# A change to a kernel

A Trainium2 kernel in Tile. Each change is traced through the code before it is run; then its result is given, and at the end why.

## The inputs

From the reference program:

~~~python
D_MODEL = 1024
BATCH = 1
SEQ = 1024
DEPTH = 1
CHUNK = 128
SG_HEADS = 8
SG_WIDTH = D_MODEL
SG_HEAD_DIM = SG_WIDTH // SG_HEADS
CV_WIDTH = D_MODEL
CV_K = 31
FFN_DIM = 2816
FFN_K = 3
EPS = 1e-6
IN_COLS = 2 * SG_WIDTH + 2 * CV_WIDTH + 2 * D_MODEL
kernel_name = "hybrid_gmlp_conformer_convffn_encoder"
_drawn_inputs = setup_inputs
def setup_inputs(seed: int = 0) -> dict:
    key = jax.random.key(seed)
    ks = jax.random.split(key, 20)
    f32 = jnp.float32
    L, D = DEPTH, D_MODEL
    def nrm(k, shape, scale):
        return jax.random.normal(k, shape, f32) * scale
    return {
        "x": jax.random.normal(ks[0], (BATCH, SEQ, D), f32),
        "norm1_g": 1.0 + nrm(ks[1], (L, D), 0.02),
        "w_in": nrm(ks[2], (L, D, IN_COLS), D ** -0.5),
        "sg_ln_g": 1.0 + nrm(ks[3], (L, SG_WIDTH), 0.02),
        "sg_ln_b": nrm(ks[4], (L, SG_WIDTH), 0.02),
        "sg_w": nrm(ks[5], (L, SG_HEADS, CHUNK, CHUNK), CHUNK ** -0.5),
        "sg_b": 1.0 + nrm(ks[6], (L, SG_HEADS, CHUNK), 0.1),
        "w_a_out": nrm(ks[7], (L, SG_WIDTH, D), SG_WIDTH ** -0.5),
        "cv_dw_w": nrm(ks[8], (L, CV_K, CV_WIDTH), CV_K ** -0.5),
        "cv_dw_b": nrm(ks[9], (L, CV_WIDTH), 0.02),
        "cv_ln_g": 1.0 + nrm(ks[10], (L, CV_WIDTH), 0.02),
        "cv_ln_b": nrm(ks[11], (L, CV_WIDTH), 0.02),
        "w_b_out": nrm(ks[12], (L, CV_WIDTH, D), CV_WIDTH ** -0.5),
        "w_o": nrm(ks[13], (L, D, D), D ** -0.5),
        "norm2_g": 1.0 + nrm(ks[14], (L, D), 0.02),
        "w_up": nrm(ks[15], (L, D, 2 * FFN_DIM), D ** -0.5),
        "ffn_dw_w": nrm(ks[16], (L, FFN_K, FFN_DIM), FFN_K ** -0.5),
        "ffn_dw_b": nrm(ks[17], (L, FFN_DIM), 0.02),
        "w_down": nrm(ks[18], (L, FFN_DIM, D), FFN_DIM ** -0.5),
        "final_g": 1.0 + nrm(ks[19], (D,), 0.02),
    }
def setup_inputs(seed=0):
    import zlib
    import numpy as np
    out = dict(_drawn_inputs(seed))
    spreads = {}
    factors = {'norm1_g': 3.482,
     'sg_ln_g': 8.0,
     'sg_ln_b': 8.0,
     'cv_dw_b': 18.937,
     'cv_ln_g': 62.352,
     'cv_ln_b': 64.0,
     'norm2_g': 12.288,
     'ffn_dw_b': 16.894,
     'final_g': 8.047,
     'sg_b': 3.819}
    for name, (base, spread) in spreads.items():
        noise = np.random.default_rng([zlib.crc32(name.encode()), seed]).standard_normal(out[name].shape)
        drawn = base * np.exp(spread * noise) if base else spread * noise
        out[name] = __import__('jax').numpy.asarray(drawn.astype(out[name].dtype))
    for name, factor in factors.items():
        out[name] = (out[name] * factor).astype(out[name].dtype)
    return out
~~~

## The kernel

This version passes the check below.

~~~python
from collections import deque
from contextlib import ExitStack
import concourse.bass as bass
import concourse.tile as tile
from concourse import mybir
from concourse.masks import make_identity
from concourse._compat import with_exitstack
F32 = mybir.dt.float32
F32R = mybir.dt.float32r
AF = mybir.ActivationFunctionType
ALU = mybir.AluOpType
PSUM = bass.MemoryType.PSUM
DRAM = bass.MemoryType.DRAM
P = 128
D = 1024
S = 1024
KT = 8
HALF = 512
NF = 22
TAPS = 31
PAD = 15
EPS = 1e-6
GROUPS = [list(range(0, 7)), list(range(7, 14)), list(range(14, 22))]
V_N1, V_CW, V_CB, V_CG, V_CBB = 0, 8, 256, 264, 272
V_N2, V_FG, V_FW, V_FB, V_SG, V_SB = 280, 288, 296, 362, 384, 392
NVEC = 400
STEP = 9.8
@with_exitstack
def encoder_block(ctx, tc, xT, w_in, w_v, w_a, w_b, w_o, w_up, w_down, sgT, sgb, vec, out):
    nc = tc.nc
    V, A, PE, SP = nc.vector, nc.scalar, nc.tensor, nc.sync
    ctx.enter_context(tc.manual_schedule(engines={mybir.EngineType.PE}))
    cp = ctx.enter_context(tc.tile_pool(name="cp", bufs=1))
    ap_ = ctx.enter_context(tc.tile_pool(name="ap", bufs=16))
    wp = ctx.enter_context(tc.tile_pool(name="wp", bufs=3))
    sp_ = ctx.enter_context(tc.tile_pool(name="sp", bufs=15))
    pp = ctx.enter_context(tc.tile_pool(name="pp", bufs=4, space=PSUM))
    dp = ctx.enter_context(tc.tile_pool(name="dp", bufs=1, space=DRAM))
    counter = [0]
    def nm(s):
        counter[0] += 1
        return f"{s}{counter[0]}"
    def abig(shape, dt=F32R):
        return ap_.tile(shape, dt, tag="a8", name=nm("a"))
    def sm(shape=(P, S), dt=F32):
        return sp_.tile(list(shape), dt, tag="s4", name=nm("s"))
    def bank2():
        return pp.tile([P, 2, HALF], F32, tag="ps", name=nm("ps"))
    vt = cp.tile([P, NVEC], F32, name="vt")
    ident = cp.tile([P, P], F32, name="ident")
    ones = cp.tile([P, P], F32, name="ones")
    eps = cp.tile([P, 1], F32, name="eps")
    csum = cp.tile([P, S], F32, name="csum")
    def vec_ap(base, i):
        return vt[:, base + i : base + i + 1]
    def split(dst_hi, dst_lo, src):
        A.copy(dst_hi, src)
        V.tensor_tensor(dst_lo, src, dst_hi.bitcast(F32), op=ALU.subtract)
    class Weights:
        def __init__(self):
            self.todo = deque()
            self.ready = deque()
        def add(self, src, shape, pool=None):
            self.todo.append((src, shape, pool))
        def fetch(self):
            if not self.todo:
                return
            src, shape, pool = self.todo.popleft()
            raw = sm(shape)
            SP.dma_start(raw, src)
            full = [shape[0], 2] + list(shape[1:])
            if pool is None:
                w = wp.tile(full, F32R, tag="w8", name=nm("w"))
            else:
                w = abig(full)
            split(w[:, 0], w[:, 1], raw)
            self.ready.append(w)
        def get(self, ahead=2):
            while len(self.ready) < ahead + 1 and self.todo:
                self.fetch()
            return self.ready.popleft()
    W = Weights()
    bg = deque()
    soon = deque()
    def pump(budget):
        while bg and budget > 0:
            cost, fn = bg.popleft()
            fn()
            budget -= cost
    def mm_half(ps, w, rhs, half, ks, first=True, last=True):
        n = len(ks)
        for i, k in enumerate(ks):
            for hw, hx in ((0, 0), (0, 1), (1, 0)):
                PE.matmul(
                    ps[:, half],
                    w[:, hw, k],
                    rhs(k, hx, half),
                    start=first and i == 0 and (hw, hx) == (0, 0),
                    stop=last and i == n - 1 and hw == 1,
                )
    def mm_both(ps, w, rhs, ks):
        n = len(ks)
        for i, k in enumerate(ks):
            if soon and i in (3, 7):
                soon.popleft()()
            for hw, hx in ((0, 0), (0, 1), (1, 0)):
                for half in range(2):
                    PE.matmul(
                        ps[:, half],
                        w[:, hw, k],
                        rhs(k, hx, half),
                        start=i == 0 and (hw, hx) == (0, 0),
                        stop=i == n - 1 and hw == 1,
                    )
    K8 = list(range(KT))
    def by_pair(tiles):
        return lambda k, h, half: tiles[half][k // 2][:, k % 2, h]
    def by_k(tiles):
        return lambda k, h, half: tiles[k][:, h, half * HALF : (half + 1) * HALF]
    def rstd_tok(ssum, dst):
        n = dst.shape[1]
        ps = bank2()
        for q in range(n):
            PE.matmul(ps[:, 0, q : q + 1], ssum[:, q * P : (q + 1) * P], ones[:, 0:1], start=True, stop=True)
        A.activation(dst, ps[:, 0, 0:n], AF.Sqrt, bias=eps, scale=1.0 / D)
        V.reciprocal(dst, dst)
    def rstd_bc(r):
        n = r.shape[1]
        ps = bank2()
        for q in range(n):
            PE.matmul(
                ps[:, q // 4, (q % 4) * P : (q % 4 + 1) * P],
                r[:, q : q + 1].to_broadcast([P, P]),
                ident,
                start=True,
                stop=True,
            )
        return ps.rearrange("p a b -> p (a b)")[:, 0 : n * P]
    def rtile(n):
        return cp.tile([P, n], F32, tag=f"r{n}", name=nm("r"), bufs=3)
    A.dma_start(vt, vec)
    make_identity(nc, ident)
    nc.gpsimd.memset(ones, 1.0)
    nc.gpsimd.memset(eps, EPS)
    WT = [P, KT, P]
    def win(kind, j):
        return w_in[{"u": 0, "a": 8, "g": 16, "ga": 24, "gb": 32}[kind] + j]
    order = [("a", 0), ("g", 0), ("a", 1), ("g", 1), ("a", 2), ("g", 2), ("a", 3), ("g", 3)]
    order += [("v", i) for i in range(8)]
    gates = [("ga", i) for i in range(8)] + [("gb", i) for i in range(8)]
    gi = iter(gates)
    for j in range(4, 8):
        order += [("a", j), ("g", j), next(gi), next(gi)]
    order += list(gi)
    order += [("u", i) for i in range(8)]
    for i, (kind, j) in enumerate(order):
        if kind == "v":
            W.add(w_v[j], [P, 2, HALF])
        else:
            W.add(win(kind, j), WT, "a" if i == 3 else None)
    for j in range(KT):
        W.add(w_a[j], WT)
    for j in range(KT):
        W.add(w_b[j], WT)
    for j in range(KT):
        W.add(w_o[j], WT, "a" if j >= 4 else None)
    for j in range(NF):
        W.add(w_up[j], WT)
        W.add(w_up[NF + j], WT)
        for g, ks in enumerate(GROUPS):
            if j == min(ks[-1] + 1, NF - 1):
                for jj in range(KT):
                    pool = "a" if g == 2 and jj >= 3 else None
                    W.add(w_down[jj, :, ks[0] : ks[-1] + 1], [P, len(ks), P], pool)
    NS = 3
    pss = [bank2() for _ in range(NS)]
    ws = []
    xs, xg = [], []
    ssum = csum
    for k in range(KT):
        if k < NS:
            W.fetch()
            ws.append(W.ready.popleft())
        x = sm()
        SP.dma_start(x, xT[k * P : (k + 1) * P])
        g = abig([P, 2, S])
        A.activation(g[:, 0], x, AF.Copy, scale=vec_ap(V_N1, k))
        V.scalar_tensor_tensor(
            g[:, 1], x, vec_ap(V_N1, k), g[:, 0].bitcast(F32), op0=ALU.mult, op1=ALU.subtract
        )
        xs.append(x)
        xg.append(g)
        q = sm()
        A.activation(q, x, AF.Square)
        if k == 0:
            V.tensor_copy(ssum, q)
        else:
            V.tensor_tensor(ssum, ssum, q, op=ALU.add)
    warm = rtile(1)
    A.activation(warm, eps, AF.Sqrt)
    W.fetch()
    x_rhs = lambda k, h, half: xg[k][:, h, half * HALF : (half + 1) * HALF]
    def start_mm(k, c):
        for hw, hx in ((0, 0), (0, 1), (1, 0)):
            for half in range(2):
                PE.matmul(
                    pss[c][:, half],
                    ws[c][:, hw, k],
                    x_rhs(k, hx, half),
                    start=k == 0 and (hw, hx) == (0, 0),
                    stop=k == KT - 1 and hw == 1,
                )
    rs = sm()
    r1 = rtile(8)
    nT = [None] * KT
    for k in range(KT):
        for c in range(NS):
            start_mm(k, c)
            if (k, c) == (4, 1):
                rstd_tok(ssum, r1)
            if (k, c) == (5, 0):
                A.copy(rs, rstd_bc(r1))
    for k in range(KT):
        V.scalar_tensor_tensor(xs[k], xs[k], vec_ap(V_N1, k), rs, op0=ALU.mult, op1=ALU.mult)
        n = abig([P, 2, S])
        split(n[:, 0], n[:, 1], xs[k])
        nT[k] = n
    n_rhs = by_k(nT)
    conv_d = dp.tile([KT, P, S], F32, name="conv_d")
    pend_a = {}
    def evac_a(ps, j, scale=None):
        t = sp_.tile([P, S + 2 * PAD], F32, tag="s4", name=nm("hb"))
        pend_a[j] = (ps, t)
        V.memset(t[:, 0:PAD], 0.0)
        V.memset(t[:, PAD + S :], 0.0)
        if scale is not None:
            V.tensor_tensor(t[:, PAD : PAD + S], ps.rearrange("p a b -> p (a b)"), scale, op=ALU.mult)
            pend_a[j] = (t[:, PAD : PAD + S], t)
    def evac_g(ps, j, scale=None):
        sg = sm()
        pg = ps.rearrange("p a b -> p (a b)")
        if scale is not None:
            V.tensor_tensor(sg, pg, scale, op=ALU.mult)
            pg = sg
        A.activation(sg, pg, AF.Sigmoid)
        psa, t = pend_a.pop(j)
        if scale is None and len(psa.shape) == 3:
            psa = psa.rearrange("p a b -> p (a b)")
        V.tensor_tensor(t[:, PAD : PAD + S], psa, sg, op=ALU.mult)
        box = {}
        def first():
            box[0], box[1] = sm(), sm()
            A.activation(box[0], t[:, 0:S], AF.Identity, bias=vec_ap(V_CB, j), scale=vec_ap(V_CW, j))
            A.activation(box[1], t[:, 1 : 1 + S], AF.Copy, scale=vec_ap(V_CW, 8 + j))
        def tap(k):
            def run():
                V.scalar_tensor_tensor(
                    box[k % 2], t[:, k : k + S], vec_ap(V_CW, k * 8 + j), box[k % 2], op0=ALU.mult, op1=ALU.add
                )
            return run
        def last():
            V.tensor_tensor(box[0], box[0], box[1], op=ALU.add)
            if j == 0:
                V.tensor_copy(csum, box[0])
            else:
                V.tensor_tensor(csum, csum, box[0], op=ALU.add)
            A.dma_start(conv_d[j], box[0])
        bg.append((0.0, first))
        for k in range(2, TAPS):
            bg.append((1.2, tap(k)))
        bg.append((2.3, last))
    cT = [None] * KT
    def conv_norm():
        mus = {}
        def mean():
            ps = bank2()
            for h in range(2):
                PE.matmul(ps[:, h], ones, csum[:, h * HALF : (h + 1) * HALF], start=True, stop=True)
            mu = sm()
            A.activation(mu, ps.rearrange("p a b -> p (a b)"), AF.Copy, scale=1.0 / D)
            mus["mu"] = mu
            bg.extend((2.3, dev(j)) for j in range(KT))
            bg.append((0.0, lambda: soon.append(var)))
        def load(j):
            mus[j] = sm()
            SP.dma_start(mus[j], conv_d[j])
        def add(j):
            q = mus.pop(("q", j))
            if j == 0:
                V.tensor_copy(csum, q)
            else:
                V.tensor_tensor(csum, csum, q, op=ALU.add)
        def dev(j):
            def run():
                if j == 0:
                    load(0)
                if j < KT - 1:
                    load(j + 1)
                t = mus.pop(j)
                V.tensor_tensor(t, t, mus["mu"], op=ALU.subtract)
                A.dma_start(conv_d[j], t)
                q = mus["q", j] = sm()
                A.activation(q, t, AF.Square)
                if j > 0:
                    add(j - 1)
                if j == KT - 1:
                    add(j)
            return run
        def var():
            mus["r"] = rtile(8)
            rstd_tok(csum, mus["r"])
            soon.append(var2)
        def var2():
            t = sm()
            A.copy(t, rstd_bc(mus["r"]))
            mus["r"] = t
            bg.extend((2.3, fin(j)) for j in range(KT))
        def low(j):
            c, t = mus.pop(("c", j))
            V.tensor_tensor(c[:, 1], t, c[:, 0].bitcast(F32), op=ALU.subtract)
            cT[j] = c
        def fin(j):
            def run():
                if j == 0:
                    load(0)
                if j < KT - 1:
                    load(j + 1)
                t = mus.pop(j)
                V.tensor_tensor(t, t, mus["r"], op=ALU.mult)
                A.activation(t, t, AF.Silu, bias=vec_ap(V_CBB, j), scale=vec_ap(V_CG, j))
                c = abig([P, 2, S])
                A.copy(c[:, 0], t)
                mus["c", j] = c, t
                if j > 0:
                    low(j - 1)
                if j == KT - 1:
                    low(j)
            return run
        soon.append(mean)
    v_d = dp.tile([S, D], F32, name="v_d")
    vst = cp.tile([P, KT, 2, 6], F32, name="vst")
    vmv = cp.tile([P, KT, 2], F32, name="vmv")
    vrs = cp.tile([P, KT], F32, name="vrs")
    vnb = cp.tile([P, KT], F32, name="vnb")
    amat = None
    sgHL = None
    mix_m = [None] * KT
    sg_raw = None
    def sg_setup():
        nonlocal amat, sgHL, sg_raw
        raw = sg_raw = sm([P, KT, P])
        SP.dma_start(raw, sgT)
        sgHL = abig([P, 2, KT, P])
        split(sgHL[:, 0], sgHL[:, 1], raw)
        amat = sm([P, KT, P])
        SP.dma_start(amat, sgb.partition_broadcast(P))
    def sg_bias():
        ps = bank2()
        for h in range(2):
            PE.matmul(ps[:, h], ones, sg_raw[:, 4 * h : 4 * h + 4], start=True, stop=True)
        pv = ps.rearrange("p a (b c) -> p (a b) c", c=P)
        for h in range(KT):
            V.scalar_tensor_tensor(
                amat[:, h], pv[:, h], vec_ap(V_SB, h), amat[:, h], op0=ALU.mult, op1=ALU.add
            )
    def v_block():
        for ch in range(2):
            pss = [bank2() for _ in range(4)]
            for kp in range(4):
                w = W.get()
                for m in range(KT):
                    for kk in range(2):
                        lt = nT[2 * kp + kk]
                        for hx, hw in ((0, 0), (0, 1), (1, 0)):
                            PE.matmul(
                                pss[m // 2][:, m % 2],
                                lt[:, hx, m * P : (m + 1) * P],
                                w[:, hw, kk],
                                start=kp == 0 and kk == 0 and (hx, hw) == (0, 0),
                                stop=kp == 3 and kk == 1 and hx == 1,
                            )
                    if kp == 3 and m % 2 == 1:
                        i = m // 2
                        t = sm([P, 2, HALF])
                        A.activation(t, pss[i], AF.Gelu_apprx_tanh)
                        for mm in range(2):
                            V.bn_stats(vst[:, 2 * i + mm, ch], t[:, mm])
                        A.dma_start(
                            v_d[2 * i * P : (2 * i + 2) * P, ch * HALF : (ch + 1) * HALF].rearrange(
                                "(m p) c -> p m c", p=P
                            ),
                            t,
                        )
                pump(STEP - (6.0 if kp == 3 else 1.2))
        for m in range(KT):
            V.bn_aggr(vmv[:, m], vst[:, m])
        A.activation(vrs, vmv[:, :, 1], AF.Sqrt, bias=eps)
        V.reciprocal(vrs, vrs)
        V.scalar_tensor_tensor(vnb, vmv[:, :, 0], -1.0, vrs, op0=ALU.mult, op1=ALU.mult)
    vhl = {}
    def mix_pre(m):
        t = sm()
        SP.dma_start(t, v_d[m * P : (m + 1) * P])
        A.activation(t, t, AF.Identity, bias=vnb[:, m : m + 1], scale=vrs[:, m : m + 1])
        vh = abig([P, 2, D])
        split(vh[:, 0], vh[:, 1], t)
        vhl[m] = vh
    def mix(m):
        if mix_m[0] is None:
            for i in range(3):
                pr = abig([P, 2, S], F32)
                mix_m[2 * i], mix_m[2 * i + 1] = pr[:, 0], pr[:, 1]
            mix_m[6], mix_m[7] = sm(), sm()
        vh = vhl.pop(m)
        ps = bank2()
        pv = ps.rearrange("p a (b c) -> p (a b) c", c=P)
        for h in range(KT):
            for hx, hw in ((0, 0), (0, 1), (1, 0)):
                PE.matmul(
                    pv[:, h], vh[:, hx, h * P : (h + 1) * P], sgHL[:, hw, h], start=(hx, hw) == (0, 0), stop=hx == 1
                )
        for h in range(KT):
            V.scalar_tensor_tensor(
                mix_m[h][:, m * P : (m + 1) * P], pv[:, h], vec_ap(V_SG, h), amat[:, h], op0=ALU.mult, op1=ALU.add
            )
    gate_d = {k: dp.tile([KT, P, S], F32, name=f"{k}_d") for k in ("ga", "gb")}
    def evac_gate(ps, kind, j):
        t = sm()
        A.activation(t, ps.rearrange("p a b -> p (a b)"), AF.Sigmoid)
        A.dma_start(gate_d[kind][j], t)
    sT = [None] * KT
    def evac_u(ps, j):
        t = sm()
        A.activation(t, ps.rearrange("p a b -> p (a b)"), AF.Gelu_apprx_tanh)
        V.tensor_tensor(t, t, mix_m[j], op=ALU.mult)
        s = abig([P, 2, S])
        split(s[:, 0], s[:, 1], t)
        sT[j] = s
    evac_a(pss[0], 0, rs)
    evac_g(pss[1], 0, rs)
    evac_a(pss[2], 1, rs)
    i = NS
    gate_n = 0
    while i < len(order):
        kind, j = order[i]
        if kind == "v":
            v_block()
            sg_bias()
            i += 8
            continue
        w = W.get()
        ps = bank2()
        mm_both(ps, w, n_rhs, K8)
        if kind == "a":
            evac_a(ps, j)
            cost = 1.2
        elif kind == "g":
            evac_g(ps, j)
            cost = 2.4
        elif kind in ("ga", "gb"):
            evac_gate(ps, kind, j)
            cost = 1.2
            if gate_n < 9:
                cost += 3.4
                if gate_n > 0:
                    mix(gate_n - 1)
                if gate_n < 8:
                    mix_pre(gate_n)
            gate_n += 1
        else:
            evac_u(ps, j)
            cost = 3.5
        if (kind, j) == ("a", 3):
            sg_setup()
        if (kind, j) == ("g", 7):
            bg.append((0.0, conv_norm))
        i += 1
        pump(STEP - cost)
    merged_d = dp.tile([KT, P, S], F32, name="merged_d")
    s_rhs, c_rhs = by_k(sT), by_k(cT)
    for j in range(KT):
        g = sm()
        SP.dma_start(g, gate_d["ga"][j])
        w = W.get()
        ps = bank2()
        mm_both(ps, w, s_rhs, K8)
        V.tensor_tensor(g, g, ps.rearrange("p a b -> p (a b)"), op=ALU.mult)
        A.dma_start(merged_d[j], g)
        pump(STEP - 2.4)
    while bg or soon:
        pump(1e9)
        if soon:
            soon.popleft()()
    mT = [None] * KT
    for j in range(KT):
        g = sm()
        SP.dma_start(g, gate_d["gb"][j])
        ma = sm()
        SP.dma_start(ma, merged_d[j])
        w = W.get()
        ps = bank2()
        mm_both(ps, w, c_rhs, K8)
        V.tensor_tensor(g, g, ps.rearrange("p a b -> p (a b)"), op=ALU.mult)
        V.tensor_tensor(g, g, ma, op=ALU.add)
        mg = abig([P, 2, S])
        split(mg[:, 0], mg[:, 1], g)
        mT[j] = mg
    m_rhs = by_k(mT)
    hT = [None] * KT
    n2 = [[None] * 4 for _ in range(2)]
    def evac_o(ps, j, half, ssum):
        cs = slice(half * HALF, (half + 1) * HALF)
        V.tensor_tensor(hT[j][:, cs], hT[j][:, cs], ps[:, half], op=ALU.add)
        q = sm([P, HALF])
        A.activation(q, hT[j][:, cs], AF.Square)
        if j == 0:
            V.tensor_copy(ssum, q)
        else:
            V.tensor_tensor(ssum, ssum, q, op=ALU.add)
    def norm2(half, r):
        cs = slice(half * HALF, (half + 1) * HALF)
        bc = rstd_bc(r)
        for kp in range(4):
            t = sm([P, 2, HALF])
            for kk in range(2):
                V.scalar_tensor_tensor(
                    t[:, kk], hT[2 * kp + kk][:, cs], vec_ap(V_N2, 2 * kp + kk), bc, op0=ALU.mult, op1=ALU.mult
                )
            n = abig([P, 2, 2, HALF])
            split(n[:, :, 0], n[:, :, 1], t)
            n2[half][kp] = n
    ssums = [csum[:, 0:HALF], csum[:, HALF:S]]
    for j in range(3):
        hT[j] = sm()
        SP.dma_start(hT[j], xT[j * P : (j + 1) * P])
        w = W.get()
        ps = bank2()
        mm_both(ps, w, m_rhs, K8)
        for half in range(2):
            evac_o(ps, j, half, ssums[half])
    tail = []
    for j in range(3, KT):
        hT[j] = sm()
        SP.dma_start(hT[j], xT[j * P : (j + 1) * P])
        w = W.get()
        ps = bank2()
        mm_half(ps, w, m_rhs, 0, K8)
        evac_o(ps, j, 0, ssums[0])
        tail.append((j, w))
    ra, rb = rtile(4), rtile(4)
    for j, w in tail:
        ps = bank2()
        mm_half(ps, w, m_rhs, 1, K8)
        evac_o(ps, j, 1, ssums[1])
        if j == 4:
            rstd_tok(ssums[0], ra)
        if j == 5:
            norm2(0, ra)
    n2_rhs = by_pair(n2)
    fT = {}
    def evac_up(pg, pv, j):
        g = pg.rearrange("p a b -> p (a b)")
        t = sm()
        A.activation(t, g, AF.Identity, bias=vec_ap(V_FB, j), scale=vec_ap(V_FW, NF + j))
        V.scalar_tensor_tensor(
            t[:, 1:S], g[:, 0 : S - 1], vec_ap(V_FW, j), t[:, 1:S], op0=ALU.mult, op1=ALU.add
        )
        V.scalar_tensor_tensor(
            t[:, 0 : S - 1], g[:, 1:S], vec_ap(V_FW, 2 * NF + j), t[:, 0 : S - 1], op0=ALU.mult, op1=ALU.add
        )
        A.activation(t, t, AF.Gelu_apprx_tanh)
        V.tensor_tensor(t, t, pv.rearrange("p a b -> p (a b)"), op=ALU.mult)
        f = abig([P, 2, S])
        split(f[:, 0], f[:, 1], t)
        fT[j] = f
    f_rhs = lambda k, h, half: fT[k][:, h, half * HALF : (half + 1) * HALF]
    def mm_down(ps, w, ks, half):
        n = len(ks)
        for i, k in enumerate(ks):
            for hw, hx in ((0, 0), (0, 1), (1, 0)):
                for hf in half:
                    PE.matmul(
                        ps[:, hf],
                        w[:, hw, i],
                        f_rhs(k, hx, hf),
                        start=i == 0 and (hw, hx) == (0, 0),
                        stop=i == n - 1 and hw == 1,
                    )
    def down(ks):
        for jj in range(KT):
            w = W.get()
            ps = bank2()
            mm_down(ps, w, ks, (0, 1))
            V.tensor_tensor(hT[jj], hT[jj], ps.rearrange("p a b -> p (a b)"), op=ALU.add)
    def up_full(j):
        wg = W.get()
        pg = bank2()
        mm_both(pg, wg, n2_rhs, K8)
        wv = W.get()
        pv = bank2()
        mm_both(pv, wv, n2_rhs, K8)
        evac_up(pg, pv, j)
    w0, w1, p0, p1 = W.get(), W.get(), bank2(), bank2()
    mm_half(p0, w0, n2_rhs, 0, K8)
    rstd_tok(ssums[1], rb)
    mm_half(p1, w1, n2_rhs, 0, K8)
    norm2(1, rb)
    w2, p2 = W.get(ahead=0), bank2()
    mm_half(p2, w2, n2_rhs, 0, K8)
    mm_half(p0, w0, n2_rhs, 1, K8)
    mm_half(p1, w1, n2_rhs, 1, K8)
    evac_up(p0, p1, 0)
    mm_half(p2, w2, n2_rhs, 1, K8)
    w3, p3 = W.get(), bank2()
    mm_both(p3, w3, n2_rhs, K8)
    evac_up(p2, p3, 1)
    for j in range(2, NF):
        up_full(j)
        for g in range(2):
            if j == GROUPS[g][-1] + 1:
                down(GROUPS[g])
    ks = GROUPS[2]
    pieces = [(0, 512), (512, 256), (768, 256)]
    ws = []
    def last_mm(p, jj):
        t0, n = pieces[p]
        if p == 0:
            ws.append(W.get())
        ps = bank2()
        pv = ps[:, 0, 0:n]
        for i, k in enumerate(ks):
            for hw, hx in ((0, 0), (0, 1), (1, 0)):
                PE.matmul(
                    pv,
                    ws[jj][:, hw, i],
                    fT[k][:, hx, t0 : t0 + n],
                    start=i == 0 and (hw, hx) == (0, 0),
                    stop=i == len(ks) - 1 and hw == 1,
                )
        h = hT[jj][:, t0 : t0 + n]
        V.tensor_tensor(h, h, pv, op=ALU.add)
        q = sm([P, n])
        A.activation(q, h, AF.Square)
        sc = csum[:, t0 : t0 + n]
        if jj == 0:
            V.tensor_copy(sc, q)
        else:
            V.tensor_tensor(sc, sc, q, op=ALU.add)
    rr = [rtile(n // P) for _, n in pieces]
    def final_a(p):
        t0, n = pieces[p]
        rstd_tok(csum[:, t0 : t0 + n], rr[p])
    def final_b(p):
        t0, n = pieces[p]
        bc = rstd_bc(rr[p])
        for jj in range(KT):
            h = hT[jj][:, t0 : t0 + n]
            V.scalar_tensor_tensor(h, h, vec_ap(V_FG, jj), bc, op0=ALU.mult, op1=ALU.mult)
            (SP if jj % 2 else A).dma_start(out[jj * P : (jj + 1) * P, t0 : t0 + n], h)
    for p in range(len(pieces)):
        for jj in range(KT):
            last_mm(p, jj)
            if p and jj == 1:
                final_a(p - 1)
            if p and jj == 3:
                final_b(p - 1)
    final_a(len(pieces) - 1)
    final_b(len(pieces) - 1)
def _layout(inputs):
    import numpy as np
    g = {k: np.asarray(v) for k, v in inputs.items()}
    def tiles(w):
        k, n = w.shape
        return np.ascontiguousarray(w.reshape(k // P, P, n // P, P).transpose(2, 1, 0, 3))
    def chan(v):
        v = v.reshape(-1, v.shape[-1] // P, P)
        return v.transpose(2, 0, 1).reshape(P, -1)
    w = g["w_in"][0]
    u, v, a, gg, ga, gb = (w[:, i * D : (i + 1) * D] for i in range(6))
    vec = np.concatenate(
        [
            chan(g["norm1_g"][0]), chan(g["cv_dw_w"][0]), chan(g["cv_dw_b"][0]), chan(g["cv_ln_g"][0]),
            chan(g["cv_ln_b"][0]), chan(g["norm2_g"][0]), chan(g["final_g"]), chan(g["ffn_dw_w"][0]),
            chan(g["ffn_dw_b"][0]), chan(g["sg_ln_g"][0]), chan(g["sg_ln_b"][0]),
        ],
        axis=1,
    )
    return {
        "xT": np.ascontiguousarray(g["x"][0].T),
        "w_in": np.concatenate([tiles(t) for t in (u, a, gg, ga, gb)]),
        "w_v": np.ascontiguousarray(v.reshape(4, 2, P, 2, HALF).transpose(3, 0, 2, 1, 4)).reshape(8, P, 2, HALF),
        "w_a": tiles(g["w_a_out"][0]),
        "w_b": tiles(g["w_b_out"][0]),
        "w_o": tiles(g["w_o"][0]),
        "w_up": tiles(g["w_up"][0]),
        "w_down": tiles(g["w_down"][0]),
        "sgT": np.ascontiguousarray(g["sg_w"][0].transpose(2, 0, 1)),
        "sgb": np.ascontiguousarray(g["sg_b"][0]),
        "vec": np.ascontiguousarray(vec),
    }
def kernel(**inputs):
    import numpy as np
    import concourse.bacc as bacc
    from concourse.bass_utils import run_bass_kernel_spmd
    nc = bacc.Bacc("TRN2", target_bir_lowering=False, num_devices=1, dynamic_dma_scratch_size=2048)
    arrays, args = {}, []
    for name, a in _layout(inputs).items():
        arrays[f"in_{name}"] = a
        args.append(nc.dram_tensor(f"in_{name}", a.shape, mybir.dt.from_np(a.dtype), kind="ExternalInput").ap())
    args.append(nc.dram_tensor("out_dram", (D, S), F32, kind="ExternalOutput").ap())
    with tile.TileContext(nc) as tc:
        encoder_block(tc, *args)
    r = run_bass_kernel_spmd(nc, [arrays], core_ids=[0])
    return np.ascontiguousarray(r.results[0]["out_dram"].T).reshape(1, S, D)
~~~

## The check

Each version is built for the chip and then run in the instruction-level simulator with its race detector on. The run must end, and the outputs must be finite and agree with the reference within bounds. A version can fail by a data race, a semaphore race, a deadlock, NaN or inf, wrong values, a read of memory that it has not written, or a refusal by the build. The simulator fills memory that was never written with NaN and refuses most reads of bytes that still belong to an earlier tile. Tile gives a tile its slot at its first write; tiles of one tag take their slots in the order in which the code first writes them, while other ready work may be reordered; a deadlock over slots is found when the kernel is built.

## Change 1, to the kernel above

~~~diff
--- before.py
+++ after.py
@@ -29,7 +29,7 @@
 def encoder_block(ctx, tc, xT, w_in, w_v, w_a, w_b, w_o, w_up, w_down, sgT, sgb, vec, out):
     nc = tc.nc
     V, A, PE, SP = nc.vector, nc.scalar, nc.tensor, nc.sync
-    ctx.enter_context(tc.manual_schedule(engines={mybir.EngineType.PE}))
+    ctx.enter_context(tc.manual_schedule(engines={V.engine, A.engine, PE.engine, SP.engine}))
     cp = ctx.enter_context(tc.tile_pool(name="cp", bufs=1))
     ap_ = ctx.enter_context(tc.tile_pool(name="ap", bufs=16))
     wp = ctx.enter_context(tc.tile_pool(name="wp", bufs=3))
@@ -59,26 +59,39 @@
     class Weights:
         def __init__(self):
             self.todo = deque()
+            self.raw = deque()
             self.ready = deque()
         def add(self, src, shape, pool=None):
             self.todo.append((src, shape, pool))
-        def fetch(self):
-            if not self.todo:
-                return
+        def issue(self, cuts=()):
             src, shape, pool = self.todo.popleft()
             raw = sm(shape)
-            SP.dma_start(raw, src)
+            edges = [0, *cuts, shape[1]]
+            for a, b in zip(edges, edges[1:]):
+                SP.dma_start(raw[:, a:b], src[:, a:b])
+            self.raw.append((raw, shape, pool))
+        def split(self, cuts=()):
+            raw, shape, pool = self.raw.popleft()
             full = [shape[0], 2] + list(shape[1:])
-            if pool is None:
-                w = wp.tile(full, F32R, tag="w8", name=nm("w"))
-            else:
-                w = abig(full)
-            split(w[:, 0], w[:, 1], raw)
+            w = wp.tile(full, F32R, tag="w8", name=nm("w")) if pool is None else abig(full)
+            edges = [0, *cuts, shape[1]]
+            for a, b in zip(edges, edges[1:]):
+                split(w[:, 0, a:b], w[:, 1, a:b], raw[:, a:b])
             self.ready.append(w)
-        def get(self, ahead=2):
-            while len(self.ready) < ahead + 1 and self.todo:
-                self.fetch()
-            return self.ready.popleft()
+            return w
+        def get(self, ahead=2, raws=1):
+            while (not self.ready) and (self.raw or self.todo):
+                if not self.raw:
+                    self.issue()
+                self.split()
+            w = self.ready.popleft()
+            while len(self.ready) < ahead and (self.raw or self.todo):
+                if not self.raw:
+                    self.issue()
+                self.split()
+            while len(self.raw) < raws and self.todo:
+                self.issue()
+            return w
     W = Weights()
     bg = deque()
     soon = deque()
@@ -179,16 +192,18 @@
     ssum = csum
     for k in range(KT):
         if k < NS:
-            W.fetch()
-            ws.append(W.ready.popleft())
+            W.issue()
         x = sm()
         SP.dma_start(x, xT[k * P : (k + 1) * P])
+        xs.append(x)
+        if k < NS:
+            ws.append(W.split())
+            W.ready.popleft()
         g = abig([P, 2, S])
         A.activation(g[:, 0], x, AF.Copy, scale=vec_ap(V_N1, k))
         V.scalar_tensor_tensor(
             g[:, 1], x, vec_ap(V_N1, k), g[:, 0].bitcast(F32), op0=ALU.mult, op1=ALU.subtract
         )
-        xs.append(x)
         xg.append(g)
         q = sm()
         A.activation(q, x, AF.Square)
@@ -198,7 +213,8 @@
             V.tensor_tensor(ssum, ssum, q, op=ALU.add)
     warm = rtile(1)
     A.activation(warm, eps, AF.Sqrt)
-    W.fetch()
+    W.issue()
+    W.split()
     x_rhs = lambda k, h, half: xg[k][:, h, half * HALF : (half + 1) * HALF]
     def start_mm(k, c):
         for hw, hx in ((0, 0), (0, 1), (1, 0)):
@@ -220,11 +236,13 @@
                 rstd_tok(ssum, r1)
             if (k, c) == (5, 0):
                 A.copy(rs, rstd_bc(r1))
-    for k in range(KT):
-        V.scalar_tensor_tensor(xs[k], xs[k], vec_ap(V_N1, k), rs, op0=ALU.mult, op1=ALU.mult)
-        n = abig([P, 2, S])
-        split(n[:, 0], n[:, 1], xs[k])
-        nT[k] = n
+    for k in range(KT + 1):
+        if k < KT:
+            V.scalar_tensor_tensor(xs[k], xs[k], vec_ap(V_N1, k), rs, op0=ALU.mult, op1=ALU.mult)
+            nT[k] = abig([P, 2, S])
+            A.copy(nT[k][:, 0], xs[k])
+        if k > 0:
+            V.tensor_tensor(nT[k - 1][:, 1], xs[k - 1], nT[k - 1][:, 0].bitcast(F32), op=ALU.subtract)
     n_rhs = by_k(nT)
     conv_d = dp.tile([KT, P, S], F32, name="conv_d")
     pend_a = {}
@@ -243,6 +261,7 @@
             V.tensor_tensor(sg, pg, scale, op=ALU.mult)
             pg = sg
         A.activation(sg, pg, AF.Sigmoid)
+        pump(1.2)
         psa, t = pend_a.pop(j)
         if scale is None and len(psa.shape) == 3:
             psa = psa.rearrange("p a b -> p (a b)")
@@ -280,7 +299,7 @@
             A.activation(mu, ps.rearrange("p a b -> p (a b)"), AF.Copy, scale=1.0 / D)
             mus["mu"] = mu
             bg.extend((2.3, dev(j)) for j in range(KT))
-            bg.append((0.0, lambda: soon.append(var)))
+            bg.append((STEP, lambda: soon.append(var)))
         def load(j):
             mus[j] = sm()
             SP.dma_start(mus[j], conv_d[j])
@@ -398,9 +417,11 @@
         V.reciprocal(vrs, vrs)
         V.scalar_tensor_tensor(vnb, vmv[:, :, 0], -1.0, vrs, op0=ALU.mult, op1=ALU.mult)
     vhl = {}
+    def mix_load(m):
+        t = vhl[m] = sm()
+        SP.dma_start(t, v_d[m * P : (m + 1) * P])
     def mix_pre(m):
-        t = sm()
-        SP.dma_start(t, v_d[m * P : (m + 1) * P])
+        t = vhl[m]
         A.activation(t, t, AF.Identity, bias=vnb[:, m : m + 1], scale=vrs[:, m : m + 1])
         vh = abig([P, 2, D])
         split(vh[:, 0], vh[:, 1], t)
@@ -432,9 +453,12 @@
     def evac_u(ps, j):
         t = sm()
         A.activation(t, ps.rearrange("p a b -> p (a b)"), AF.Gelu_apprx_tanh)
+        pump(1.2)
         V.tensor_tensor(t, t, mix_m[j], op=ALU.mult)
         s = abig([P, 2, S])
-        split(s[:, 0], s[:, 1], t)
+        A.copy(s[:, 0], t)
+        pump(1.2)
+        V.tensor_tensor(s[:, 1], t, s[:, 0].bitcast(F32), op=ALU.subtract)
         sT[j] = s
     evac_a(pss[0], 0, rs)
     evac_g(pss[1], 0, rs)
@@ -449,6 +473,15 @@
             i += 8
             continue
         w = W.get()
+        mixing = kind in ("ga", "gb") and gate_n < 10
+        if mixing:
+            if gate_n < 8:
+                mix_load(gate_n)
+            if gate_n > 1:
+                mix(gate_n - 2)
+            if 0 < gate_n < 9:
+                mix_pre(gate_n - 1)
+            gate_n += 1
         ps = bank2()
         mm_both(ps, w, n_rhs, K8)
         if kind == "a":
@@ -460,13 +493,6 @@
         elif kind in ("ga", "gb"):
             evac_gate(ps, kind, j)
             cost = 1.2
-            if gate_n < 9:
-                cost += 3.4
-                if gate_n > 0:
-                    mix(gate_n - 1)
-                if gate_n < 8:
-                    mix_pre(gate_n)
-            gate_n += 1
         else:
             evac_u(ps, j)
             cost = 3.5
@@ -475,36 +501,51 @@
         if (kind, j) == ("g", 7):
             bg.append((0.0, conv_norm))
         i += 1
-        pump(STEP - cost)
+        pump(STEP - cost - (3.4 if mixing else 0.0))
     merged_d = dp.tile([KT, P, S], F32, name="merged_d")
     s_rhs, c_rhs = by_k(sT), by_k(cT)
+    def load(src):
+        t = sm()
+        SP.dma_start(t, src)
+        return t
+    g = load(gate_d["ga"][0])
+    store = None
     for j in range(KT):
-        g = sm()
-        SP.dma_start(g, gate_d["ga"][j])
         w = W.get()
+        nxt = load(gate_d["ga"][j + 1]) if j < KT - 1 else None
         ps = bank2()
         mm_both(ps, w, s_rhs, K8)
+        if store:
+            A.dma_start(*store)
         V.tensor_tensor(g, g, ps.rearrange("p a b -> p (a b)"), op=ALU.mult)
-        A.dma_start(merged_d[j], g)
+        store = merged_d[j], g
+        g = nxt
         pump(STEP - 2.4)
+    A.dma_start(*store)
     while bg or soon:
         pump(1e9)
         if soon:
             soon.popleft()()
     mT = [None] * KT
+    def low_m(j, t):
+        V.tensor_tensor(mT[j][:, 1], t, mT[j][:, 0].bitcast(F32), op=ALU.subtract)
+    g, ma = load(gate_d["gb"][0]), load(merged_d[0])
+    late = None
     for j in range(KT):
-        g = sm()
-        SP.dma_start(g, gate_d["gb"][j])
-        ma = sm()
-        SP.dma_start(ma, merged_d[j])
         w = W.get()
+        if j < KT - 1:
+            nxt = load(gate_d["gb"][j + 1]), load(merged_d[j + 1])
         ps = bank2()
         mm_both(ps, w, c_rhs, K8)
         V.tensor_tensor(g, g, ps.rearrange("p a b -> p (a b)"), op=ALU.mult)
         V.tensor_tensor(g, g, ma, op=ALU.add)
-        mg = abig([P, 2, S])
-        split(mg[:, 0], mg[:, 1], g)
-        mT[j] = mg
+        mT[j] = abig([P, 2, S])
+        A.copy(mT[j][:, 0], g)
+        if late:
+            low_m(*late)
+        late = j, g
+        g, ma = nxt
+    low_m(*late)
     m_rhs = by_k(mT)
     hT = [None] * KT
     n2 = [[None] * 4 for _ in range(2)]
@@ -520,15 +561,23 @@
     def norm2(half, r):
         cs = slice(half * HALF, (half + 1) * HALF)
         bc = rstd_bc(r)
-        for kp in range(4):
-            t = sm([P, 2, HALF])
-            for kk in range(2):
-                V.scalar_tensor_tensor(
-                    t[:, kk], hT[2 * kp + kk][:, cs], vec_ap(V_N2, 2 * kp + kk), bc, op0=ALU.mult, op1=ALU.mult
-                )
-            n = abig([P, 2, 2, HALF])
-            split(n[:, :, 0], n[:, :, 1], t)
-            n2[half][kp] = n
+        late = None
+        for kp in range(5):
+            new = None
+            if kp < 4:
+                t = sm([P, 2, HALF])
+                for kk in range(2):
+                    V.scalar_tensor_tensor(
+                        t[:, kk], hT[2 * kp + kk][:, cs], vec_ap(V_N2, 2 * kp + kk), bc, op0=ALU.mult, op1=ALU.mult
+                    )
+                n = abig([P, 2, 2, HALF])
+                A.copy(n[:, :, 0], t)
+                n2[half][kp] = n
+                new = n, t
+            if late:
+                n, t = late
+                V.tensor_tensor(n[:, :, 1], t, n[:, :, 0].bitcast(F32), op=ALU.subtract)
+            late = new
     ssums = [csum[:, 0:HALF], csum[:, HALF:S]]
     for j in range(3):
         hT[j] = sm()
~~~

### Trace

1. Hunks in order.
 - `manual_schedule(engines=...)`: PE only becomes V, A, PE and SP, so four queues run in written order.
 - `Weights`: `fetch` becomes `issue` (raw in tag s4, DMA on SP) and `split` (tile in w8 or a8, written by A then V). `get` pops first, refills `ready` to 2, then keeps 1 raw.
 - Prologue: `issue`, x load, `split`; `xs.append` earlier.
 - nT loop: low half one trip late, 9 trips.
 - `evac_g`, `evac_u`: `pump(1.2)` inside. `var` costs STEP.
 - `mix_load`, `mix_pre`, `mix`: gate steps 0 to 9, before the matmuls.
 - w_a and w_b loops: loads one trip early, store one late, low half one late.
 - `norm2`: low half one trip late, 5 trips.

2. Prologue. At k=0 the order is raw DMA, x DMA, `ws.append(W.split())`, then `W.ready.popleft()`. `split` appends to `ready` and returns the same tile, so the pop removes just that one. The inner call `split(w[:, 0, a:b], ...)` inside the method resolves to the enclosing function `split`, not to the method, since class scope is skipped. With `cuts=()` the edges are [0, shape[1]], one piece covering everything. s4 holds 8 xs plus a raw and a q: under 15. Legal.

3. nT loop. k=0 writes nT[0][:,0] only; k=1 writes nT[1][:,0] and nT[0][:,1]; k=8 writes nT[7][:,1]. All 16 halves are written. a8: 8 xg, weight 3, then nT; the 17th tile needs an xg slot, whose last readers (`start_mm`) precede it in PE order and depend on nothing later. Closed by that order.

4. Mix. Gate 0: `mix_load(0)`. Gate 1: `mix_load(1)`, `mix_pre(0)`. Gate 2: `mix_load(2)`, `mix(0)`, `mix_pre(1)`. Gate 9: `mix(7)` alone. `vhl[m]` is first the loaded t, then overwritten by vh before `mix(m)` pops it one step later. Every m of 0 to 7 is mixed by gate 9, and the u columns come later in `order`, so `mix_m[j]` is complete there.

5. w_a loop. `store` of trip j is issued in trip j+1, the last one after the loop, before `load(merged_d[0])`. The DRAM tile dependency is tracked by Tile. In w_b, at j=7 `nxt` keeps its old value and is assigned but never used. `low_m(*late)` closes mT[7]. `norm2` trip 4 closes n[3]. No unwritten half is seen in any of these.

6. Now the queues: which slot waits had been absorbed by A and V running other work first? Tag w8 has `bufs=3`. Steady state of `get`: pop one, split one, leaving 2 ready. Current plus 2 ready is 3, and the previous weight's matmuls are already written. That fits wherever each weight is used before the next `get`.

7. Where is a weight popped without being used before the next `get`? Two places. The first is the `tail` loop: w_o 3 (w8) is held while 4 to 7 are pool "a". At get of w_o 7: split up22; w8 holds w_o3, up0, up22: 3 slots. That fits. The second part of the tail then reads w_o3 with `mm_half(ps, w, m_rhs, 1, K8)`, which releases it. `norm2(0, ra)` and its rstd sit inside that second part, after w_o3's read, and ask for no w8 tile.

8. The second place is `w0, w1, p0, p1 = W.get(), W.get(), bank2(), bank2()`. Before it, `ready` is [up0, up22] and `raw` is [up1]; the todo order is `W.add(w_up[j], WT)`, `W.add(w_up[NF + j], WT)`, all with pool None; w_down is first added at j=7.
 First get: pop up0 as w0; ready has 1, so split up1 into the third w8 slot (that of w_o3); issue raw up23.
 Second get: pop up22 as w1; ready is [up1], below ahead=2, so split up23. w8 then holds w0, w1, up1, all with readers still unwritten. up23 is a fourth tile against 3 slots.

9. Does anything release one of the three before A needs the slot? The first write of up23 is `A.copy(dst_hi, src)`. A is now in written order, so everything later on A stands behind it.
 - w0's last reader: `mm_half(p0, w0, n2_rhs, 1, K8)`.
 - w1's last reader: `mm_half(p1, w1, n2_rhs, 1, K8)`.
 - up1 is w2; its last reader is `mm_half(p2, w2, n2_rhs, 1, K8)`.
 All three read half 1 of n2, made by `norm2(1, rb)`.

10. `norm2(1, rb)` starts with `rstd_bc(r)`, matmuls on `rb`. `rb` comes from `rstd_tok(ssums[1], rb)`: `A.activation(dst, ..., AF.Sqrt, ...)` and then `V.reciprocal`. That activation is written after the two `W.get()` calls, so it is behind the blocked copy on A. The n2 high halves, `A.copy(n[:, :, 0], t)`, are behind it too. V is stuck likewise at the subtract for up23. The cycle closes: A.copy(up23) waits for a w8 release; the release waits for PE's half 1 matmuls; those wait for n2[1]; n2[1] waits for A's Sqrt; the Sqrt waits for A.copy(up23).

11. Was the cycle open before the change? The old `get` also called for a fourth w8 tile there, but only PE was held to written order, so A's Sqrt and V's work could go ahead of the waiting copy. The single line `engines={V.engine, A.engine, PE.engine, SP.engine}` removes that freedom. `W.get(ahead=0)` for w2 comes after the damage, as the second get already asked for the fourth tile.

12. Remaining places. a8 in the u steps: nT 8, mix pairs falling 3 to 0 as j=1, 3, 5 pass, and sT growing to 8: peak 16. fT 8 plus n2 8 is 16. Neither exceeds the pool. The s4 total in the gate steps (backlog of hb tiles, box pairs, amat, mix_m[6] and [7]) depends on pump arithmetic and is not fully summed; an overrun there would be the same kind of failure. For engine hazards, Tile supplies the semaphores.

13. Weighing. The rearranged loops keep all data complete and no illegal operand was found. The w8 cycle holds on every schedule the four fixed queues allow, and slot deadlocks are found while building, before any value is computed. The forecast is a deadlock over tag w8 at the second `W.get()` of the w0, w1 line.

Verdict before the run: it deadlocks (chance of passing: 5 in 100).

### Result

The version deadlocked.

~~~text
DeadlockException: Deadlock detected!
Tile a294_3397 (needed by I-3398, InstTensorCopy from kernel.py::351) is waiting for a slot of tag 'a8' of pool 'ap' (bufs=16); all of that tag's slots are held by a152_1709, a153_1710, a269_3258, a285_3366, a286_3369, a288_3375, a290_3383, a292_3390, a41_343, a42_346, a43_350, a44_354, a45_358, a46_362, a47_366, a48_370.
If the tiles on a line above must be live at the same time, raise bufs= for their tag or give some of them another tag.
  line 760, in kernel: with tile.TileContext(nc) as tc:
~~~

## Trying a fix

The message names tag a8, not w8. Counting nm names, a41 to a48 are nT, a152 and a153 the last two mix pairs, a269 and a286 sT[0] and sT[1], and a285, a288, a290 and a292 cT[0] to cT[3]: 8 + 2 + 2 + 4 = 16. The tile a294 is cT[4]. In u step 1, two pump(1.2) calls and pump(6.3) run fin(0) to fin(4). With A in written order, cT[4]'s copy stands before the Gelu of u2, while nT needs u7's matmuls and a pair needs u3's multiply. Step 12 left cT out. The new engines list set it off. The fins must start after u7, when nT's readers are written; holding var back keeps written order. Steps 8 to 10 show w8's separate fourth tile, mended too.

~~~diff
--- before.py
+++ after.py
@@ -96,4 +96,5 @@
     bg = deque()
     soon = deque()
+    held = deque()
     def pump(budget):
         while bg and budget > 0:
@@ -300,5 +301,5 @@
             mus["mu"] = mu
             bg.extend((2.3, dev(j)) for j in range(KT))
-            bg.append((STEP, lambda: soon.append(var)))
+            bg.append((STEP, lambda: held.append(var)))
         def load(j):
             mus[j] = sm()
@@ -503,4 +504,5 @@
         i += 1
         pump(STEP - cost - (3.4 if mixing else 0.0))
+    soon.extend(held)
     merged_d = dp.tile([KT, P, S], F32, name="merged_d")
     s_rhs, c_rhs = by_k(sT), by_k(cT)
@@ -650,5 +652,5 @@
         mm_both(pv, wv, n2_rhs, K8)
         evac_up(pg, pv, j)
-    w0, w1, p0, p1 = W.get(), W.get(), bank2(), bank2()
+    w0, w1, p0, p1 = W.get(), W.get(ahead=1), bank2(), bank2()
     mm_half(p0, w0, n2_rhs, 0, K8)
     rstd_tok(ssums[1], rb)
~~~

The u steps then need at most 16 a8 slots, with nT releasable at u7; the w_a loop holds 8 sT and 8 cT. var and var2 run in its first mm_both, and four fins follow in each of two trips. Tag s4 needs about 9 there. With ahead=1, w8 holds w0, w1 and up1 only, until their readers are written. The risk is a later slot count, hidden so far by this early stop; the recount finds none. Chance of passing: 82 in 100.

The patched version passed the check.

The pass confirms that both deadlocks are gone, though neither hunk was run alone, and the patched version was not run on a chip. It cures the fault for the check and gives up running the fins under the u columns. "The fins must start after u7" is too strict: with 15 slots in use at u6, one `cT` would fit. `held` is flushed once, so a `var` still in `bg` then would be lost; the drain loop could flush it again.

## Why change 1 failed

A slot frees only when its tile's last use, read or write, is done. On an engine held to written order, a first write that waits for a slot also holds back everything written after it, so at least one holder's release must not depend on that later work. At `cT[4]` all sixteen holders' releases did. This rests on the code and the build's message. Before the change A was not held, so its later work could pass the waiting copy.

On a chip. The build stops while the instructions are being ordered, so no program exists and nothing reaches a chip.

The trace in hindsight. The outcome was forecast, but by another cycle. Step 12 is where it went wrong: "Neither exceeds the pool" counts nT, the mix pairs and sT, and omits the `cT` tiles that `fin` writes during u. Step 13's "a deadlock over tag w8" is therefore false of the first deadlock. The w8 count of steps 7 to 10 recounts correctly but concerns a later place; no run shows it by itself, and the patched version removes it with `W.get(ahead=1)`. Step 7's "Two places" misses a third, harmless one: `last_mm` keeps its weights in `ws` over three pieces, but only three of them have tag w8 and no later weight asks for a slot. The s4 total left open in step 12 proved to fit in the patched version, which builds.

To carry over. When a change holds an engine to written order, or moves background work on an engine so held, count each tag's slots including tiles that the background closures allocate. Wherever a first write must wait for a slot, check that at least one holder can be released without work that lies behind that write, directly or through another engine.
